# Two layer stacks with attention, recurrence and gated feed-forward blocks

A Trainium2 kernel in raw Bass, and a series of changes to it. Each change is traced through the code, then its result is given.

The kernel runs four layers of a first stack and two of a second on 256 tokens, keeping activations in SBUF and streaming weights from HBM through a ring of six slots. The SP queue loads a unit into `raw`, the scalar engine copies it to `hi`, the vector engine writes the rest to `lo`, and the tensor engine forms each `product` from three matmuls. `take` issues the splits up to four units ahead, ordered by the counts `landed`, `hi_done`, `lo_done` and `used`. In `feed_forward` each of 22 tiles goes through an up projection into banks 4 to 6, a three-tap convolution, a gate, a copy into `hid`, and a down projection accumulated in banks 0 to 3. Every order between engines is a mark, a semaphore with a count, which `Lane.wait` turns into a wait, shifted by the turn's counts inside a loop.

## The inputs

The reference program's inputs, by name, type and shape:

~~~text
x: float32 [1, 256, 1024]
mem: float32 [1, 256, 1024]
a_w_qkv: float32 [2, 1024, 1536]
a_sinks: float32 [2, 16]
a_w_o: float32 [2, 1024, 1024]
b_w_in: float32 [1, 1024, 2048]
b_conv_w: float32 [1, 4, 1024]
b_conv_b: float32 [1, 1024]
b_w_rgate: float32 [1, 4, 256, 256]
b_b_rgate: float32 [1, 1024]
b_w_igate: float32 [1, 4, 256, 256]
b_b_igate: float32 [1, 1024]
b_lambda: float32 [1, 1024]
b_w_o: float32 [1, 1024, 1024]
c_w_down: float32 [1, 1024, 704]
c_q_norm: float32 [1, 384]
c_kv_norm: float32 [1, 256]
c_w_uq: float32 [1, 384, 1536]
c_w_ukv: float32 [1, 256, 2048]
c_w_o: float32 [1, 1024, 1024]
mem_w_kv: float32 [1024, 2048]
x_w_q: float32 [4, 1024, 1024]
x_w_o: float32 [4, 1024, 1024]
f_w_up: float32 [4, 1024, 5632]
f_conv_w: float32 [4, 3, 5632]
f_conv_b: float32 [4, 5632]
f_w_down: float32 [4, 2816, 1024]
ln_g: float32 [4, 3, 1024]
ln_b: float32 [4, 3, 1024]
mem_2: float32 [1, 256, 1024]
norm_mix_2: float32 [2, 1024]
norm_mem_2: float32 [2, 1024]
norm_ffn_2: float32 [2, 1024]
w_in_fox_2: float32 [1, 1024, 2572]
b_forget_2: float32 [1, 12]
w_in_dil_2: float32 [1, 1024, 2560]
w_mem_kv_2: float32 [2, 1024, 512]
w_out_2: float32 [2, 1024, 1024]
w_up_2: float32 [2, 1024, 5632]
conv_w_2: float32 [2, 3, 5632]
conv_b_2: float32 [2, 5632]
w_down_2: float32 [2, 2816, 1024]
norm_final_2: float32 [1024]
~~~

## The kernel

This version passes the check below. Parts that the changes do not touch are left out, as marked.

~~~python
from contextlib import ExitStack, contextmanager
import concourse.bass as bass
from concourse import mybir
F32 = mybir.dt.float32
F32R = mybir.dt.float32r
ACT = mybir.ActivationFunctionType
ALU = mybir.AluOpType
AX = mybir.AxisListType.X
P = 128
SEQ = 256
TB = SEQ // P
D = 1024
KT = D // P
DEPTH = 4
DEPTH_2 = 2
ALPHA = (2.0 * DEPTH) ** 0.25
LN_EPS = 1e-5
RMS_EPS = 1e-6
FF = 2816
FT = FF // P
TAPS = 3
A_HEADS, A_KV, HD = 16, 4, 64
C_HEADS, C_NOPE, C_ROPE, C_V, C_QR, C_KVR = 8, 128, 64, 128, 384, 256
X_HEADS, X_HD = 4, 256
LRU_TAPS, LRU_C = 4, 8.0
MIX_HEADS, MEM_HEADS = 12, 4
D_MIX, D_MEMQ = MIX_HEADS * HD, MEM_HEADS * HD
UNIT = 1024
RING = 6
AHEAD = 4
BANK = 512
class Count:
    def __init__(self, prog, name, by=1):
        self.prog, self.by, self.n = prog, by, 0
        self.sem = prog.ctx.enter_context(prog.nc.semaphore(name))
    def up(self, ins):
        ins.then_inc(self.sem, self.by)
        self.n += 1
        return self.now()
    def now(self):
        return (self, self.n, self.prog.loop is not None)
    def at(self, n):
        return (self, n, self.prog.loop is not None)
class Lane:
    def __init__(self, prog, eng, name):
        self.prog, self.eng = prog, eng
        self.done = Count(prog, name)
        self.seen = {}
    def wait(self, *marks):
        for m in marks:
            if isinstance(m, list):
                self.wait(*m)
                continue
            count, n, inside = m
            if n <= 0 and not inside:
                continue
            key = (count, inside)
            if self.seen.get(key, -1) >= n:
                continue
            self.seen[key] = n
            if inside:
                i, per = self.prog.loop
                self.eng.wait_ge(count.sem, i * (per[count] * count.by) + n * count.by)
            else:
                self.eng.wait_ge(count.sem, n * count.by)
    def __call__(self, after, issue):
        self.wait(*after)
        return self.done.up(issue(self.eng))
class Program:
    def __init__(self, nc, ctx):
        self.nc, self.ctx, self.loop = nc, ctx, None
        self.pe = Lane(self, nc.tensor, "pe_done")
        self.act = Lane(self, nc.scalar, "act_done")
        self.dve = Lane(self, nc.vector, "dve_done")
        self.pool = Lane(self, nc.gpsimd, "pool_done")
        self.sp = Lane(self, nc.sync, "sp_done")
        self.lanes = [self.pe, self.act, self.dve, self.pool, self.sp]
    @contextmanager
    def repeat(self, times, per):
        start = {c: c.n for c in per}
        for lane in self.lanes:
            lane.seen = {k: v for k, v in lane.seen.items() if not k[1]}
        with self.nc.Fori(0, times) as i:
            self.loop = (i, per)
            yield i
        self.loop = None
        for c, n in per.items():
            assert c.n - start[c] == n, (c.sem, c.n - start[c], n)
            c.n = start[c] + n * times
        for lane in self.lanes:
            lane.seen = {k: v for k, v in lane.seen.items() if not k[1]}
    def sbuf(self, name, shape, dt=F32):
        return self.ctx.enter_context(self.nc.sbuf_tensor(name, shape, dt))
class Split:
    def __init__(self, prog, name, tiles):
        self.hi = prog.sbuf(name + "_hi", [P, tiles, SEQ], F32R)
        self.lo = prog.sbuf(name + "_lo", [P, tiles, SEQ], F32R)
        self.ready, self.busy = [[]] * tiles, []
class WeightStream:
    def __init__(self, prog, total):
        self.prog, self.total = prog, total
        self.raw = prog.sbuf("w_raw", [P, RING, UNIT])
        self.hi = prog.sbuf("w_hi", [P, RING, UNIT], F32R)
        self.lo = prog.sbuf("w_lo", [P, RING, UNIT], F32R)
        self.landed = [Count(prog, f"w_landed{s}", 16) for s in range(RING)]
        self.hi_done = Count(prog, "w_hi_done")
        self.lo_done = Count(prog, "w_lo_done")
        self.used = Count(prog, "w_used")
        self.next = 0
        self.split_next = 0
        self.hold = None
    def counts(self, units):
        per = {c: units // RING for c in self.landed}
        per.update({self.hi_done: units, self.lo_done: units, self.used: units})
        return per
    def skip(self, units):
        self.next += units
        self.split_next += units
    def split(self):
        v, p = self.split_next, self.prog
        self.split_next += 1
        if v >= self.total and p.loop is None:
            return
        s = v % RING
        p.act.wait(self.landed[s].at(v // RING + 1), self.used.at(v - RING + 1))
        self.hi_done.up(p.nc.scalar.copy(self.hi[:, s, :], self.raw[:, s, :]))
        p.dve.wait(self.hi_done.at(v + 1))
        self.lo_done.up(p.nc.vector.tensor_tensor(
            self.lo[:, s, :], self.raw[:, s, :], self.hi[:, s, :].bitcast(F32), ALU.subtract))
    def catch_up(self):
        last = self.next - 1 + AHEAD
        if self.hold is not None:
            last = min(last, self.hold + RING - 1)
        while self.split_next <= last:
            self.split()
    def take(self, src):
        u, p = self.next, self.prog
        self.next += 1
        s, (_, k, n) = u % RING, src.shape
        p.sp.wait(self.lo_done.at(u - RING + 1))
        self.landed[s].up(p.nc.sync.dma_start(
            self.raw[:, s, 0:k * n].rearrange("p (k n) -> p k n", k=k), src))
        self.catch_up()
        p.pe.wait(self.lo_done.at(u + 1))
        return [t[:, s, 0:k * n].rearrange("p (k n) -> p k n", k=k) for t in (self.hi, self.lo)]
def product(nc, out, stat, mov, first, last):
    nc.tensor.matmul(out, stat[0], mov[0], start=first, stop=False)
    nc.tensor.matmul(out, stat[0], mov[1], start=False, stop=False)
    return nc.tensor.matmul(out, stat[1], mov[0], start=False, stop=last)
def rows(ap, n=P):
    return ap.rearrange("(k p) n -> p k n", p=n)
class Model:
    def __init__(self, nc, ctx, t, total):
# ... lines 154 to 162 left out
        self.psum = ctx.enter_context(nc.psum_tensor("psum", [P, 8, BANK], F32))
# ... lines 164 to 204 left out
    def load(self, dst, src, after=(), count=None):
        if count is None:
            count = self.loads[self.load_turn % len(self.loads)]
            self.load_turn += 1
            self.pool.wait(count.now())
        self.pool.wait(*after)
        with self.nc.allow_non_contiguous_dma(reason="small parameter"):
            ins = self.nc.gpsimd.dma_start(dst, src)
        return count.up(ins)
    def bank(self, wide=False):
        k = self.turn % 8 if wide else 4 + self.turn % 4
        self.turn += 1
        self.pe.wait(*self.bank_free[k])
        return k
    def params(self):
# ... lines 220 to 240 left out
        at = 0
        for j, (name, parts) in enumerate(batches):
            if name is not None:
                self.col[name] = at
            r = 0
            for a in parts:
                self.load(stage[r:r + a.shape[0], j * P:(j + 1) * P], a, (), self.par_loads)
                r += a.shape[0]
            self.par_jobs.append((stage[0:r, j * P:(j + 1) * P], r, at))
            at += r
        self.par_loaded = self.par_loads.now()
    def turn_params(self):
        for src, r, at in self.par_jobs:
            k = self.bank()
            m = self.pe([self.par_loaded, self.consts],
                        lambda e: e.transpose(self.psum[:, k, 0:r], src, self.ident[0:r, 0:r]))
            m = self.act([m], lambda e: e.copy(self.par[:, at:at + r], self.psum[:, k, 0:r]))
            self.bank_free[k] = [m]
        self.par_ready = m
        self.dve.wait(m)
    def cols(self, name, off, n):
        a = self.col[name] + off
        return self.par[:, a:a + n]
    def split_out(self, dst, tiles, src, after=(), scale=None):
        hi, lo = dst.hi[:, tiles, :], dst.lo[:, tiles, :]
        m = self.act([*after, *dst.busy], lambda e: e.copy(hi, src))
        m2 = self.dve([m], lambda e: e.tensor_tensor(lo, src, hi.bitcast(F32), ALU.subtract))
        for j in range(tiles.start, tiles.stop):
            dst.ready[j] = [m2]
        return m2
    def to_features(self, src, ntiles, dst, tile0, after, gain=None, bias=None):
        banks, marks = {}, {}
        for b in range(TB):
            self.pe.wait(self.consts)
            self.pe.wait(after[b])
            for j in range(ntiles):
                if j % 2 == 0 and b == 0:
                    banks[j] = self.bank()
                k = banks[j - j % 2]
                ins = self.nc.tensor.transpose(
                    self.psum[:, k, (j % 2) * SEQ + b * P:(j % 2) * SEQ + (b + 1) * P], src(b, j), self.ident[:])
                if b == TB - 1 and (j % 2 == 1 or j == ntiles - 1):
                    marks[j - j % 2] = self.pe.done.up(ins)
        scaled = None
        for j, m in marks.items():
            k, nt = banks[j], min(2, ntiles - j)
            out = self.psum[:, k, :].rearrange("p (a n) -> p a n", a=2)
            tiles = slice(tile0 + j, tile0 + j + nt)
            if gain is None:
                self.bank_free[k] = [self.split_out(dst, tiles, out[:, 0:nt, :], [m])]
                continue
            f = self.fresh_turn % 2
            self.fresh_turn += 1
            tmp = self.fresh[:, f]
            m1 = self.act([m, *self.fresh_busy[f]], lambda e: e.activation(
                tmp[:, 0, :], out[:, 0, :], ACT.Identity, scale=gain[:, j:j + 1],
                bias=0.0 if bias is None else bias[:, j:j + 1]))
            if nt == 2:
                g = gain[:, j + 1:j + 2]
                if bias is None:
                    m1 = self.dve([m1], lambda e: e.tensor_scalar(tmp[:, 1, :], out[:, 1, :], g, None, ALU.mult))
                else:
                    m1 = self.dve([m1], lambda e: e.tensor_scalar(
                        tmp[:, 1, :], out[:, 1, :], g, bias[:, j + 1:j + 2], ALU.mult, ALU.add))
            self.bank_free[k] = [m1]
            if scaled is not None:
                self.split_scaled(dst, *scaled)
            scaled = (f, tiles, nt, m1)
        if scaled is not None:
            self.split_scaled(dst, *scaled)
    def split_scaled(self, dst, f, tiles, nt, m):
        self.fresh_busy[f] = [self.split_out(dst, tiles, self.fresh[:, f, 0:nt, :], [m])]
    def rsqrt(self, src, col, eps, after):
        r = self.norm[:, col:col + 2]
        m = self.dve(after, lambda e: e.tensor_scalar(r, src, eps, None, ALU.add))
        return self.pool([m, self.half_neg], lambda e: e.tensor_tensor(r, r, self.eps_pow[:], ALU.pow))
    def feature_out(self, out, unit, x, x0=0):
        hi, lo = unit
        n = hi.shape[1]
        for k in range(n):
            self.pe.wait(x.ready[x0 + k])
            ins = product(self.nc, out, (hi[:, k, :], lo[:, k, :]),
                          (x.hi[:, x0 + k, :], x.lo[:, x0 + k, :]), k == 0, k == n - 1)
        return ins
    def token_out(self, outs, units, x, ktiles):
        k0 = 0
        for src in units:
            hi, lo = self.w.take(src)
            kn = hi.shape[1]
            for b in range(TB):
                tb = slice(b * P, (b + 1) * P)
                for k in range(kn):
                    self.pe.wait(x.ready[k0 + k])
                    ins = product(self.nc, outs[b], (x.hi[:, k0 + k, tb], x.lo[:, k0 + k, tb]),
                                  (hi[:, k, :], lo[:, k, :]), k0 + k == 0, k0 + k == ktiles - 1)
            k0 += kn
            m = self.w.used.up(ins)
        x.busy = [m]
        return m
    def project_features(self, w, col0, tiles, dst, x, scale=None):
        j0 = 0
        if w.shape[0] == D:
            ks = [self.bank(), self.bank()]
            units = [self.w.take(rows(w)[:, :, col0 + j * P:col0 + (j + 1) * P]) for j in range(2)]
            for k in range(KT):
                self.pe.wait(x.ready[k])
                for (hi, lo), b in zip(units, ks):
                    ins = product(self.nc, self.psum[:, b, 0:SEQ], (hi[:, k, :], lo[:, k, :]),
                                  (x.hi[:, k, :], x.lo[:, k, :]), k == 0, k == KT - 1)
                    if k == KT - 1:
                        m = self.w.used.up(ins)
                        d = dst[:, ks.index(b), :]
                        if scale is None:
                            m1 = self.act([m], lambda e: e.copy(d, self.psum[:, b, 0:SEQ]))
                        else:
# ... lines 356 to 359 left out
        for j in range(j0, tiles, 2):
# ... lines 361 to 363 left out
            for a in range(nt):
                c = col0 + (j + a) * P
                unit = self.w.take(rows(w)[:, :, c:c + P])
                m = self.w.used.up(self.feature_out(out[:, a, :], unit, x))
            d = dst[:, j:j + nt, :]
            if scale is None:
                m1 = self.act([m], lambda e: e.copy(d, out[:, 0:nt, :]))
            else:
                m1 = self.act([m], lambda e: e.activation(d, out[:, 0:nt, :], ACT.Copy, scale=scale))
            self.bank_free[k] = [m1]
        x.busy = [m]
        return m1
    def project_tokens(self, w, col0, n, x):
        kn = 2 if n > 256 else 4 if n > P else KT
        ks = [self.bank() for _ in range(TB)]
        outs = [self.psum[:, k, 0:n] for k in ks]
        units = [rows(w)[:, j:j + kn, col0:col0 + n] for j in range(0, KT, kn)]
        m = self.token_out(outs, units, x, KT)
        return ks, outs, m
    def out_project(self, w, x, part_done):
        half = lambda c: [rows(w)[:, j:j + 2, c * BANK:(c + 1) * BANK] for j in range(0, KT, 2)]
        for b in range(TB):
            self.pe.wait(*self.bank_free[2 * b])
        m = self.token_out([self.psum[:, 2 * b, :] for b in range(TB)], half(0), x, KT)
        for b in range(TB):
            self.pe.wait(*self.bank_free[2 * b + 1])
        self.w.hold = self.w.next
        for b in range(TB):
            part_done(b, 0, m)
        units = [self.w.take(src) for src in half(1)]
        for b in range(TB):
            tb = slice(b * P, (b + 1) * P)
            for k in range(KT):
                hi, lo = units[k // 2]
                ins = product(self.nc, self.psum[:, 2 * b + 1, :], (x.hi[:, k, tb], x.lo[:, k, tb]),
                              (hi[:, k % 2, :], lo[:, k % 2, :]), k == 0, k == KT - 1)
                if b == TB - 1 and k % 2 == 1:
                    m = self.w.used.up(ins)
            if b < TB - 1:
                m = self.pe.done.up(ins)
            part_done(b, 1, m)
        self.w.hold = None
        x.busy = [m]
    def rope(self, src, heads, b, dst, after):
        src = src.rearrange("p (h d) -> p h d", d=HD)
        cos = self.rope_cos[:, b, :].unsqueeze(1).broadcast_to([P, heads, HD])
        sin = self.rope_sin[:, b, :].unsqueeze(1).broadcast_to([P, heads, HD])
        swap = self.swap[:, 0:heads * HD].rearrange("p (h d) -> p h d", d=HD)
        h = HD // 2
        self.dve(after, lambda e: e.tensor_tensor(dst, src, cos, ALU.mult))
        self.dve(self.swap_busy, lambda e: e.tensor_tensor(swap[:, :, 0:h], src[:, :, h:HD], sin[:, :, 0:h],
                                                           ALU.mult))
        m = self.dve([], lambda e: e.tensor_tensor(swap[:, :, h:HD], src[:, :, 0:h], sin[:, :, h:HD], ALU.mult))
        done = self.dve([m], lambda e: e.tensor_tensor(dst, dst, swap, ALU.add))
        self.swap_busy = [done]
        return m, done
    def turn_half(self, half, ntiles, dst, done):
        m = self.turn_tokens(lambda b, i: self.tok[:, b, half * BANK + i * P:half * BANK + (i + 1) * P],
                             ntiles, dst, [done])
        self.tok_half_busy[half] = self.tok_busy
        return m
    def rotated(self, w, col, n, half, dst, waiting):
        ks, outs, m = self.project_tokens(w, col, n, self.xt)
        for b in range(TB):
            read, done = self.rope(outs[b], n // HD, b, self.tok[:, b, half * BANK:half * BANK + n].rearrange(
                "p (h d) -> p h d", d=HD), [m, *self.tok_half_busy[half]])
            self.bank_free[ks[b]] = [read]
        if waiting is not None:
            self.turn_half(*waiting)
        return (half, n // P, dst, done)
    def turn_tokens(self, src, ntiles, dst, after):
        for j in range(0, ntiles, 2):
            nt = min(2, ntiles - j)
            k = self.bank()
            out = self.psum[:, k, :].rearrange("p (a n) -> p a n", a=2)
            self.pe.wait(*after)
            for a in range(nt):
                for b in range(TB):
                    ins = self.nc.tensor.transpose(out[:, a, b * P:(b + 1) * P], src(b, j + a), self.ident[:])
            m = self.pe.done.up(ins)
            m1 = self.act([m], lambda e: e.copy(dst[:, j:j + nt, :], out[:, 0:nt, :]))
            self.bank_free[k] = [m1]
        self.tok_busy = [m]
        return m1
    def attend(self, groups, per, score, value, dst, ready, scale=1.0, mask=False, row_add=None,
               sink=None):
        nc = self.nc
# ... lines 451 to 586 left out
    def norm_apply(self, b):
        m, z, mean, r = self.normed[b]
        self.normed[b] = self.dve([m], lambda e: e.tensor_scalar(z, z, mean, r, ALU.subtract, ALU.mult))
    def norm_finish(self, l, k, last=False):
        idx = l * 3 + k
        self.norm_apply(1)
        done = self.normed[1]
        if not last:
            self.to_features(lambda b, j: self.n_tok[:, b, j * P:(j + 1) * P], KT, self.xt, 0,
                             self.normed, self.cols("ln_g", idx * KT, KT), self.cols("ln_b", idx * KT, KT))
            pe_read = self.pe.done.now()
        for b in range(TB):
            z, x = self.n_tok[:, b, :], self.x_tok[:, b, :]
            m = self.pool([done, *self.rows_in], lambda e: e.tensor_tensor(x, z, self.gain_row[:], ALU.mult))
            m = self.pool([m], lambda e: e.tensor_tensor(x, x, self.bias_row[:], ALU.add))
        self.x_ready = self.row_busy = [m]
        self.n_busy = [m] if last else [m, pe_read]
    def rms(self, src, width, dst, after, col, busy=()):
        before = self.act.done.now()
        squares = self.e[:].rearrange("p a b n -> p (a b n)")
        for b in range(TB):
            m = self.act([*after, before], lambda e: e.activation(
                squares[:, b * D:b * D + width], src(b), ACT.Square,
                accum_out=self.norm[:, col + b:col + b + 1]))
        m = self.dve([m], lambda e: e.tensor_scalar(
            self.norm[:, col:col + 2], self.norm[:, col:col + 2], 1.0 / width, None, ALU.mult))
        r = self.rsqrt(self.norm[:, col:col + 2], col + 2, RMS_EPS, [m])
        for b in range(TB):
            m = self.dve([r, *busy], lambda e: e.tensor_scalar(
                dst(b), src(b), self.norm[:, col + 2 + b:col + 3 + b], None, ALU.mult))
        return m
    def log1p(self, e, s, w, after):
        m = self.dve(after, lambda v: v.tensor_scalar(w, e, 2.0, None, ALU.add))
        m = self.dve([m], lambda v: v.reciprocal(w, w))
        m = self.dve([m], lambda v: v.tensor_tensor(s, e, w, ALU.mult))
        m = self.dve([m], lambda v: v.tensor_tensor(w, s, s, ALU.mult))
        m = self.dve([m], lambda v: v.tensor_scalar(e, w, 1.0 / 15, None, ALU.mult))
        for c in (13, 11, 9, 7, 5, 3):
            m = self.dve([m], lambda v: v.scalar_tensor_tensor(e, e, 1.0 / c, w, ALU.add, ALU.mult))
        m = self.dve([m], lambda v: v.scalar_tensor_tensor(s, e, 1.0, s, ALU.add, ALU.mult))
        return self.dve([m], lambda v: v.tensor_scalar(s, s, 2.0, None, ALU.mult))
# ... lines 628 to 642 left out
    def load_mask(self, name):
        src = self.t[name]
        self.mask_in = [self.load(self.mask[:, 0:P], src[0:P, 0:P], [self.dve.done.now()]),
                        self.load(self.mask[:, P:P + SEQ], src[P:SEQ, :])]
    def sliding_attention(self, j, part_done):
# ... lines 648 to 664 left out
        for c in range(2):
            waiting = self.rotated(w, c * BANK, BANK, 1 - c, self.qt[:, 4 * c:4 * c + 4, :], waiting)
        ks, outs, m = self.project_tokens(w, 2 * BANK + kw, kw, self.xt)
        for b in range(TB):
# ... lines 669 to 672 left out
        def score(h, out):
            p0, n = (h % 2) * HD, h // (A_HEADS // A_KV)
            for b in range(TB):
                o = out(b)
                ins = nc.tensor.matmul(o, self.qt[p0:p0 + HD, h // 2, b * P:(b + 1) * P],
                                       self.kt[p0:p0 + HD, n, 0:o.shape[1]], start=True, stop=True)
            return ins
        def value(h):
            n = h // (A_HEADS // A_KV)
            return [(0, (h % 2) * HD, HD, lambda c: self.v[:, c, n * HD:(n + 1) * HD])]
# ... lines 683 to 768 left out
    def latent_attention(self, part_done):
# ... lines 770 to 844 left out
        def score(h, out):
            p0 = (h % 2) * C_ROPE
            for b in range(TB):
                tb = slice(b * P, (b + 1) * P)
                o = out(b)
                n = o.shape[1]
                nc.tensor.matmul(o, self.qt[:, h, tb], self.kt[:, h, 0:n], start=True, stop=False)
                ins = nc.tensor.matmul(o, self.qrt[p0:p0 + C_ROPE, h // 2, tb],
                                       self.krt[p0:p0 + C_ROPE, 0:n], start=False, stop=True)
            return ins
        self.attend([([2 * g, 2 * g + 1], slice(2 * g, 2 * g + 2)) for g in range(C_HEADS // 2)], 2, score,
                    lambda h: [(h % 2, 0, C_V, lambda c: self.v[:, c, h * C_V:(h + 1) * C_V])],
                    self.xt, [m1], (C_NOPE + C_ROPE) ** -0.5, mask=True)
        self.out_project(t["c_w_o"][0], self.xt, part_done)
    def cross_attention(self, l, part_done):
# ... lines 860 to 862 left out
        def score(h, out):
            for b in range(TB):
                for q in range(per_head):
                    ins = nc.tensor.matmul(out(b), self.qt[:, per_head * h + q, b * P:(b + 1) * P],
                                           self.mem_kt[:, per_head * h + q, :],
                                           start=q == 0, stop=q == per_head - 1)
            return ins
        def value(h):
            return [(q, 0, P, (lambda q: lambda c: self.mem_v[:, c, h * X_HD + q * P:h * X_HD + (q + 1) * P])(q))
                    for q in range(per_head)]
        self.attend([([h], slice(per_head * h, per_head * (h + 1))) for h in range(X_HEADS)], 1,
                    score, value, self.xt, [m, self.mem_ready], X_HD ** -0.5)
        self.out_project(t["x_w_o"][l], self.xt, part_done)
    def seed_accumulators(self):
        for k in range(4):
            self.pe.wait(self.zeros_done, *self.bank_free[k])
            self.nc.tensor.matmul(self.psum[:, k, :], self.zeros[:, 0:P], self.zeros[:], start=True,
                                  stop=False, skip_group_check=True)
    def feed_forward(self, up, down, params, silu_half):
        nc, w, psum = self.nc, self.w, self.psum
        up, down = rows(up), rows(down)
        c0 = self.col[params]
        conv, act_out = self.qt, self.kt
        hid = self.hid
        for k in range(4, 8):
            self.pe.wait(*self.bank_free[k])
        V, A = self.dve.done, self.act.done
        v0, a0 = V.n, A.n
        VT, AT = 6, 4
        def conv_tile(m, i):
            s = m % 2
            off = (lambda q: slice(c0 + q, c0 + q + 1)) if i is None else \
                  (lambda q: bass.ds(i * 2 + (c0 + q), 1))
            col = (lambda q: self.par[:, off(q)])
            out = psum[:, 4 + s, :].rearrange("p (a n) -> p a n", a=2)
            self.pe.wait(V.at(v0 + VT * (m - 2) + 4))
            if m == 0:
                out = [out[:, 0, :], psum[:, 6, 0:SEQ]]
                units = [w.take(up[:, :, half * FT * P:half * FT * P + P]) for half in range(2)]
                for k in range(KT):
                    self.pe.wait(self.xt.ready[k])
                    for half, (hi, lo) in enumerate(units):
                        ins = product(nc, out[half], (hi[:, k, :], lo[:, k, :]),
                                      (self.xt.hi[:, k, :], self.xt.lo[:, k, :]), k == 0, k == KT - 1)
                        if k == KT - 1:
                            made = w.used.up(ins)
            else:
                out = [out[:, 0, :], out[:, 1, :]]
                for half in range(2):
                    c = slice((half * FT + m) * P, (half * FT + m + 1) * P) if i is None else \
                        bass.ds(i * (2 * P) + (half * FT + m) * P, P)
                    unit = w.take(up[:, :, c])
                    made = w.used.up(self.feature_out(out[half], unit, self.xt))
            self.act.wait(made, V.at(v0 + VT * (m - 2) + 5))
            for half in range(2):
                t = half * FT + m
                base = self.act([], lambda e: e.activation(
                    conv[:, 2 * s + half, :], out[half], ACT.Identity,
                    scale=col((TAPS - 1) * 2 * FT + t), bias=col(TAPS * 2 * FT + t)))
            self.dve.wait(base)
            order = (silu_half, 1 - silu_half)
            for d in range(1, TAPS):
                for half in order:
                    t = half * FT + m
                    cv = conv[:, 2 * s + half, :]
                    self.dve([V.at(V.n - 1)] if d > 1 else [], lambda e: e.scalar_tensor_tensor(
                        cv[:, d:SEQ], out[half][:, 0:SEQ - d], col((TAPS - 1 - d) * 2 * FT + t),
                        cv[:, d:SEQ], ALU.mult, ALU.add))
            conv_done = V.now()
            sil, prod = act_out[:, s, :], act_out[:, 2 + s, :]
            ms = self.act([V.at(V.n - 1)], lambda e: e.activation(sil, conv[:, 2 * s + silu_half, :], ACT.Silu))
            mp = self.dve([ms, conv_done], lambda e: e.tensor_tensor(
                prod, sil, conv[:, 2 * s + 1 - silu_half, :], ALU.mult))
            hi, lo = hid.hi[:, s, :], hid.lo[:, s, :]
            mh = self.act([mp, made], lambda e: e.copy(hi, prod))
            return self.dve([mh], lambda e: e.tensor_tensor(lo, prod, hi.bitcast(F32), ALU.subtract))
        def down_tile(m, i, last=False):
            s = m % 2
            rowsel = slice(m, m + 1) if i is None else bass.ds(i * 2 + m, 1)
            hi, lo = w.take(down[:, rowsel, :])
            self.pe.wait(V.at(v0 + VT * (m + 1)))
            marks = []
            for b in range(TB):
                if last and b > 0:
                    marks.append(self.pe.done.up(ins))
                tb = slice(b * P, (b + 1) * P)
                for c in range(2):
                    cs = slice(c * BANK, (c + 1) * BANK)
                    mov = (hi[:, 0, cs], lo[:, 0, cs])
                    stat = (hid.hi[:, s, tb], hid.lo[:, s, tb])
                    for q, (x, y) in enumerate(((0, 0), (0, 1), (1, 0))):
                        ins = nc.tensor.matmul(psum[:, 2 * b + c, :], stat[x], mov[y], start=False,
                                               stop=last and q == 2, skip_group_check=True)
            return [*marks, w.used.up(ins)]
        self.act.wait(V.at(v0))
        conv_tile(0, None)
        per = w.counts(RING)
        per.update({V: 2 * VT, A: 2 * AT})
        with self.p.repeat((FT - 2) // 2, per) as i:
            for m in (1, 2):
                conv_tile(m, i)
                down_tile(m - 1, i)
        self.w.skip((FT - 2) // 2 * RING - RING)
        conv_tile(FT - 1, None)
        down_tile(FT - 2, None)
        m = down_tile(FT - 1, None, last=True)
        self.xt.busy = [m[-1]]
        for k in range(4, 8):
            self.bank_free[k] = [V.now()]
        return m
    def norm_to_features(self, src, gain, after):
        m = self.rms(lambda b: src[:, b, :], D, lambda b: self.n_tok[:, b, :], after, 8,
                     self.n_busy)
        self.to_features(lambda b, j: self.n_tok[:, b, j * P:(j + 1) * P], KT, self.xt, 0, [m, m], gain)
        self.n_busy = [self.pe.done.now()]
    def add_part(self, b, c, mark):
        h = self.x_tok[:, b, c * BANK:(c + 1) * BANK]
        m = self.dve([mark, *self.x_ready], lambda e: e.tensor_tensor(h, h, self.psum[:, 2 * b + c, :], ALU.add))
        self.bank_free[2 * b + c] = [m]
        if b == TB - 1 and c == 1:
            self.x_ready = [m]
    def second_memory_norm(self):
        m = self.load(self.tok[:], rows(self.t["mem_2"]), [*self.tok_busy])
        tok = lambda b: self.tok[:, b, :]
        return self.rms(tok, D, tok, [m], 12)
    def second_memory_features(self, l, done):
        self.to_features(lambda b, j: self.tok[:, b, j * P:(j + 1) * P], KT, self.xt, 0, [done, done],
                         self.cols("norms_2", (DEPTH_2 + l) * KT, KT))
        self.tok_busy = [self.pe.done.now()]
    def second_memory(self, l):
        w = self.t["w_mem_kv_2"][l]
        self.project_features(w, 0, D_MEMQ // P, self.mem_kt, self.xt)
        ks, outs, m = self.project_tokens(w, D_MEMQ, D_MEMQ, self.xt)
        for b in range(TB):
            m1 = self.act([m], lambda e: e.copy(self.mem_v[:, b, 0:D_MEMQ], outs[b]))
            self.bank_free[ks[b]] = [m1]
        self.mem_ready = m1
    def small_attention(self, heads, qt, kt, v, tile0, ready, **how):
        nc = self.nc
        extra = how.pop("extra", None)
        def score(h, out):
            p0 = (h % 2) * HD
            for b in range(TB):
                o = out(b)
                ins = nc.tensor.matmul(o, qt[p0:p0 + HD, h // 2, b * P:(b + 1) * P],
                                       kt[p0:p0 + HD, h // 2, 0:o.shape[1]], start=True, stop=extra is None)
                if extra is not None:
                    ins = extra(h, p0, o)
            return ins
        self.attend([([2 * g, 2 * g + 1], slice(tile0 + g, tile0 + g + 1)) for g in range(heads // 2)], 2,
                    score, lambda h: [(0, (h % 2) * HD, HD, lambda c: v[:, c, h * HD:(h + 1) * HD])],
                    self.xt, ready, **how)
    def values_2(self, w, col0):
        for c, n in ((0, BANK), (BANK, D_MIX - BANK)):
            ks, outs, m = self.project_tokens(w, col0 + c, n, self.xt)
            for b in range(TB):
                m1 = self.act([m], lambda e: e.copy(self.v[:, b, c:c + n], outs[b]))
                self.bank_free[ks[b]] = [m1]
        return m1
    def forgetting_attention(self):
# ... lines 1023 to 1035 left out
        H = MIX_HEADS
# ... lines 1037 to 1062 left out
        def minus_c(h, p0, out):
            return nc.tensor.matmul(out, self.ident[p0:p0 + HD, p0 + h:p0 + h + 1].broadcast_to([HD, P]),
                                    self.krt[p0:p0 + HD, 0:out.shape[1]], start=False, stop=True)
# ... lines 1066 to 1068 left out
    def dilated_attention(self):
# ... lines 1070 to 1074 left out
        for part, dst in ((0, self.qt), (1, self.kt)):
            for c, n in ((0, BANK), (BANK, D_MIX - BANK)):
                waiting = self.rotated(w, part * D_MIX + c, n, half, dst[:, c // P:(c + n) // P, :], waiting)
                half = 1 - half
        self.values_2(w, 2 * D_MIX)
        self.turn_half(*waiting)
        m = self.project_features(w, 3 * D_MIX, D_MEMQ // P, self.qrt, self.xt)
        self.small_attention(MIX_HEADS, self.qt, self.kt, self.v, 0, [m], scale=HD ** -0.5, mask=True)
    def build(self):
        t, p = self.t, self.p
        self.hid = Split(p, "hid", 2)
        self.mem_keys_values()
        self.turn_params()
        self.to_features(lambda b, j: self.x_tok[:, b, j * P:(j + 1) * P], KT, self.xt, 0, self.x_ready * 2)
        self.x_ready.append(self.pe.done.now())
        kinds = [self.sliding_attention, lambda j, f: self.recurrent_block(f),
                 lambda j, f: self.latent_attention(f)]
        for l in range(DEPTH):
            last = l == DEPTH - 1
            kinds[l % 3](l // 3, self.norm_sink(l, 0))
            self.norm_finish(l, 0)
            self.cross_attention(l, self.norm_sink(l, 1))
            self.seed_accumulators()
            self.norm_finish(l, 1)
            if last:
                mem_tok = self.second_memory_norm()
            sink = self.norm_sink(l, 2)
            m = self.feed_forward(t["f_w_up"][l], t["f_w_down"][l], ("f", l), 0)
            if last:
                self.second_memory_features(0, mem_tok)
            for b in range(TB):
                for c in range(2):
                    sink(b, c, m[b])
            self.norm_finish(l, 2, last)
        for l in range(DEPTH_2):
            self.second_memory(l)
            self.norm_to_features(self.x_tok, self.cols("norms_2", l * KT, KT), self.x_ready)
            if l % 2 == 0:
                self.forgetting_attention()
            else:
                self.dilated_attention()
            self.small_attention(MEM_HEADS, self.qrt, self.mem_kt, self.mem_v, D_MIX // P,
                                 [self.mem_ready], scale=HD ** -0.5)
            self.out_project(t["w_out_2"][l], self.xt, self.add_part)
            self.seed_accumulators()
            self.norm_to_features(self.x_tok, self.cols("norms_2", (2 * DEPTH_2 + l) * KT, KT), self.x_ready)
            if l < DEPTH_2 - 1:
                mem_tok = self.second_memory_norm()
            m = self.feed_forward(t["w_up_2"][l], t["w_down_2"][l], ("g", l), 1)
            if l < DEPTH_2 - 1:
                self.second_memory_features(l + 1, mem_tok)
            for b in range(TB):
                for c in range(2):
                    self.add_part(b, c, m[b])
        m0 = self.load(self.gain_row[:], t["norm_final_2"].partition_broadcast(P), self.row_busy)
        m = self.rms(lambda b: self.x_tok[:, b, :], D, lambda b: self.n_tok[:, b, :], self.x_ready, 8,
                     self.n_busy)
        for b in range(TB):
            z = self.n_tok[:, b, :]
            m1 = self.dve([m, m0], lambda e: e.tensor_tensor(z, z, self.gain_row[:], ALU.mult))
        self.finish(self.n_tok, [m1])
    def finish(self, src, after):
        self.units = self.w.next
        self.sp.wait(*after)
        m = self.stores.up(self.nc.sync.dma_start(rows(self.t["out"]), src[:]))
        self.sp.wait(m)
def two_stacks_kernel(nc, tensors, total_units):
    with ExitStack() as ctx:
        t = dict(tensors)
        for name in ("x", "mem", "mem_2", "out"):
            t[name] = t[name].rearrange("a s d -> (a s) d")
        model = Model(nc, ctx, t, total_units)
        model.build()
        return model.units
_INS = ["x", "mem", "a_w_qkv", "a_sinks", "a_w_o", "b_w_in", "b_conv_w", "b_conv_b", "b_w_rgate",
        "b_b_rgate", "b_w_igate", "b_b_igate", "b_lambda", "b_w_o", "c_w_down", "c_q_norm", "c_kv_norm",
# ... lines 1151 to 1154 left out
UNITS = 635
def shape_constants():
    import numpy as np
    f = np.float32
    i, j = np.arange(SEQ)[:, None], np.arange(SEQ)[None, :]
# ... lines 1160 to 1174 left out
def kernel(**inputs):
# ... lines 1176 to 1181 left out
    for name, a in [(n, inputs[n]) for n in _INS] + list(shape_constants().items()):
        a = _np.ascontiguousarray(a)
        arrays[f"in_{name}_dram"] = a
        tensors[name] = nc.dram_tensor(f"in_{name}_dram", a.shape, _mybir.dt.from_np(a.dtype),
                                       kind="ExternalInput").ap()
    tensors["out"] = nc.dram_tensor("out_0_dram", (1, SEQ, D), F32, kind="ExternalOutput").ap()
# ... lines 1188 to 1191 left out
~~~

## The check

Each version is built for the chip and then run in the instruction-level simulator with its race detector on. The run must end, and the outputs must be finite and agree with the reference within bounds. A version can fail by a data race (a PSUM bank conflict among them), a semaphore race, a deadlock, NaN or inf, wrong values, a read of memory that it has not written, or a refusal by the build. The simulator fills memory that was never written with NaN and refuses most reads of bytes that still belong to an earlier tile.

## Change 1, to the kernel above

~~~diff
--- before.py
+++ after.py
@@ -895,7 +895,8 @@
                   (lambda q: bass.ds(i * 2 + (c0 + q), 1))
             col = (lambda q: self.par[:, off(q)])
             out = psum[:, 4 + s, :].rearrange("p (a n) -> p a n", a=2)
-            self.pe.wait(V.at(v0 + VT * (m - 2) + 4))
+            if m >= 2:
+                self.pe.wait(V.at(v0 + VT * (m - 2) + 4))
             if m == 0:
                 out = [out[:, 0, :], psum[:, 6, 0:SEQ]]
                 units = [w.take(up[:, :, half * FT * P:half * FT * P + P]) for half in range(2)]
@@ -913,7 +914,10 @@
                         bass.ds(i * (2 * P) + (half * FT + m) * P, P)
                     unit = w.take(up[:, :, c])
                     made = w.used.up(self.feature_out(out[half], unit, self.xt))
-            self.act.wait(made, V.at(v0 + VT * (m - 2) + 5))
+            freed = [down_tile(m - 2, i)] if m >= 2 else []
+            self.act.wait(made)
+            if m >= 2:
+                self.act.wait(V.at(v0 + VT * (m - 2) + 5))
             for half in range(2):
                 t = half * FT + m
                 base = self.act([], lambda e: e.activation(
@@ -934,42 +938,51 @@
             mp = self.dve([ms, conv_done], lambda e: e.tensor_tensor(
                 prod, sil, conv[:, 2 * s + 1 - silu_half, :], ALU.mult))
             hi, lo = hid.hi[:, s, :], hid.lo[:, s, :]
-            mh = self.act([mp, made], lambda e: e.copy(hi, prod))
-            return self.dve([mh], lambda e: e.tensor_tensor(lo, prod, hi.bitcast(F32), ALU.subtract))
-        def down_tile(m, i, last=False):
+            mh = self.act([mp, *freed], lambda e: e.copy(hi, prod))
+            self.dve([mh], lambda e: e.tensor_tensor(lo, prod, hi.bitcast(F32), ALU.subtract))
+        def down_tile(m, i):
             s = m % 2
             rowsel = slice(m, m + 1) if i is None else bass.ds(i * 2 + m, 1)
             hi, lo = w.take(down[:, rowsel, :])
             self.pe.wait(V.at(v0 + VT * (m + 1)))
-            marks = []
             for b in range(TB):
-                if last and b > 0:
-                    marks.append(self.pe.done.up(ins))
-                tb = slice(b * P, (b + 1) * P)
                 for c in range(2):
-                    cs = slice(c * BANK, (c + 1) * BANK)
-                    mov = (hi[:, 0, cs], lo[:, 0, cs])
-                    stat = (hid.hi[:, s, tb], hid.lo[:, s, tb])
-                    for q, (x, y) in enumerate(((0, 0), (0, 1), (1, 0))):
-                        ins = nc.tensor.matmul(psum[:, 2 * b + c, :], stat[x], mov[y], start=False,
-                                               stop=last and q == 2, skip_group_check=True)
-            return [*marks, w.used.up(ins)]
+                    ins = down_part(s, (hi, lo), b, c, False)
+            return w.used.up(ins)
+        def down_part(s, unit, b, c, last):
+            cs, tb = slice(c * BANK, (c + 1) * BANK), slice(b * P, (b + 1) * P)
+            stat = (hid.hi[:, s, tb], hid.lo[:, s, tb])
+            for x, y in ((0, 0), (0, 1), (1, 0)):
+                ins = nc.tensor.matmul(psum[:, 2 * b + c, :], stat[x], unit[y][:, 0, cs], start=False,
+                                       stop=last and x == 1, skip_group_check=True)
+            return ins
         self.act.wait(V.at(v0))
         conv_tile(0, None)
+        conv_tile(1, None)
         per = w.counts(RING)
         per.update({V: 2 * VT, A: 2 * AT})
         with self.p.repeat((FT - 2) // 2, per) as i:
-            for m in (1, 2):
+            for m in (2, 3):
                 conv_tile(m, i)
-                down_tile(m - 1, i)
         self.w.skip((FT - 2) // 2 * RING - RING)
-        conv_tile(FT - 1, None)
-        down_tile(FT - 2, None)
-        m = down_tile(FT - 1, None, last=True)
-        self.xt.busy = [m[-1]]
+        w.hold = w.next
+        units = [w.take(down[:, m:m + 1, :]) for m in (FT - 2, FT - 1)]
+        marks = []
+        for b in range(TB):
+            for c in range(2):
+                for m in (FT - 2, FT - 1):
+                    self.pe.wait(V.at(v0 + VT * (m + 1)))
+                    ins = down_part(m % 2, units[m - FT + 2], b, c, m == FT - 1)
+                    if b == TB - 1 and c == 1:
+                        marks.append(w.used.up(ins))
+                if b < TB - 1 or c == 0:
+                    marks.append(self.pe.done.up(ins))
+        w.hold = None
+        marks = [marks[0:2], [marks[2], marks[4]]]
+        self.xt.busy = [marks[-1][-1]]
         for k in range(4, 8):
             self.bank_free[k] = [V.now()]
-        return m
+        return marks
     def norm_to_features(self, src, gain, after):
         m = self.rms(lambda b: src[:, b, :], D, lambda b: self.n_tok[:, b, :], after, 8,
                      self.n_busy)
@@ -1104,7 +1117,7 @@
                 self.second_memory_features(0, mem_tok)
             for b in range(TB):
                 for c in range(2):
-                    sink(b, c, m[b])
+                    sink(b, c, m[b][c])
             self.norm_finish(l, 2, last)
         for l in range(DEPTH_2):
             self.second_memory(l)
@@ -1125,7 +1138,7 @@
                 self.second_memory_features(l + 1, mem_tok)
             for b in range(TB):
                 for c in range(2):
-                    self.add_part(b, c, m[b])
+                    self.add_part(b, c, m[b][c])
         m0 = self.load(self.gain_row[:], t["norm_final_2"].partition_broadcast(P), self.row_busy)
         m = self.rms(lambda b: self.x_tok[:, b, :], D, lambda b: self.n_tok[:, b, :], self.x_ready, 8,
                      self.n_busy)
~~~

The change moves each `down_tile` into the `conv_tile` two steps later, issues two conv tiles before the loop, and interleaves the last two down tiles by output bank. Two things are to be checked: whether every unit that `split` awaits on `landed` inside the loop is loaded by some `take`, also in the last `feed_forward`, and whether `hid` is rewritten only after `down_tile(m - 2)` has read it.

The `take` of unit u issues every split up to u + 4. With `UNITS` = 635 the last `feed_forward` has units 569 to 634. Tiles 0 and 1 take 569 to 572, the (22 - 2) // 2 = 10 turns take six each, 573 to 632, and the tail takes 633 and 634.

In the last turn the take of 631, tile 21's second up half, issues split 635. `split` returns early only when `p.loop is None`, so the scalar engine waits on `landed[635 % 6]`, slot 5, for a unit that is never taken. Behind that wait stand tile 21's `base`, `Silu` and copy. The vector engine waits for `hi_done` of the same split, so `V` stops, and the tensor engine parks in the tail on `V.at(v0 + VT * (m + 1))` for tile 21. The SP queue ends its loads with 634.

For `hid`, the copy waits for `freed`, raised by the last matmul of `down_tile(m - 2)`. Matmuls complete in program order (the Trainium skill, "TensorE: Matmul & The Clock Gate"), so that place holds, but the wait on slot 5 is never met.

Verdict: it deadlocks.

Result: the version deadlocked.

~~~text
DeadlockException: Deadlock detected!
simulate(): machine quiescent with 42 timeline(s) still parked — deadlock:
  core 0 I-15263: parked on SemWait { wait: SyncWait { sync_type: semaphore, id: 110, ant_name: Some("w_landed5"), wait_mode: sem_ge_reg, wait_value: None, wait_reg: Some("Activation_tmp_14982") }, receive_overhead_ns: 8 }
  core 0 I-15267: parked on SemWait { wait: SyncWait { sync_type: semaphore, id: 111, ant_name: Some("w_hi_done"), wait_mode: sem_ge_reg, wait_value: None, wait_reg: Some("DVE_tmp_15264") }, receive_overhead_ns: 7 }
  core 0 I-15308: parked on DeviceAcquire { device: Engine { engine: Activation, component: WAIT_STAGE }, role: OTHER, parts: DeviceParts { mask: 65535, mode: 0 } }
[cut]
~~~

## Change 2, to the kernel above

~~~diff
--- before.py
+++ after.py
@@ -895,7 +895,8 @@
                   (lambda q: bass.ds(i * 2 + (c0 + q), 1))
             col = (lambda q: self.par[:, off(q)])
             out = psum[:, 4 + s, :].rearrange("p (a n) -> p a n", a=2)
-            self.pe.wait(V.at(v0 + VT * (m - 2) + 4))
+            if m >= 2:
+                self.pe.wait(V.at(v0 + VT * (m - 2) + 4))
             if m == 0:
                 out = [out[:, 0, :], psum[:, 6, 0:SEQ]]
                 units = [w.take(up[:, :, half * FT * P:half * FT * P + P]) for half in range(2)]
~~~

The change makes the tensor engine's wait on `V` at the head of `conv_tile` conditional on `m >= 2`, where `m` is the printed index and not the turn's tile number. Two things are to be checked: whether bank 5 of `psum` has been fully read before each loop turn's `conv_tile(1, i)` writes it, and whether tiles 0 and 1 find their banks free through `bank_free`.

In turn i, `conv_tile(1, i)` writes tile 2i + 1 into bank 5, which held tile 2i - 1. A tile raises `V` six times: four `scalar_tensor_tensor` reads of `out`, the product, the `lo` subtraction. They follow the scalar reads through `self.dve.wait(base)`, and the last bank read of tile 2i - 1 is count v0 + 12i - 2. The tensor queue has already passed `down_tile(1, i - 1)`, whose `V.at(v0 + VT * (m + 1))` stands at v0 + 12 + 12(i - 1) = v0 + 12i. That exceeds the count needed, so bank 5 is read out.

Tile 0 writes banks 4 and 6, and turn 0's tile 1 writes bank 5. `feed_forward` opens with `self.pe.wait(*self.bank_free[k])` for banks 4 to 7. The `to_features` call before it takes four banks by `4 + self.turn % 4`, each of 4 to 7 once. Each `bank_free[k]` holds the vector op on the second half, which itself waits for the scalar read of the first. These marks cover every reader, and the wait kept for `m >= 2` is unchanged.

Verdict: it passes the check.

Result: the version passed the check.

## Change 3, to the kernel above

~~~diff
--- before.py
+++ after.py
@@ -280,36 +280,30 @@
                 ins = self.nc.tensor.transpose(
                     self.psum[:, k, (j % 2) * SEQ + b * P:(j % 2) * SEQ + (b + 1) * P], src(b, j), self.ident[:])
                 if b == TB - 1 and (j % 2 == 1 or j == ntiles - 1):
-                    marks[j - j % 2] = self.pe.done.up(ins)
-        scaled = None
-        for j, m in marks.items():
-            k, nt = banks[j], min(2, ntiles - j)
-            out = self.psum[:, k, :].rearrange("p (a n) -> p a n", a=2)
-            tiles = slice(tile0 + j, tile0 + j + nt)
-            if gain is None:
-                self.bank_free[k] = [self.split_out(dst, tiles, out[:, 0:nt, :], [m])]
-                continue
-            f = self.fresh_turn % 2
-            self.fresh_turn += 1
-            tmp = self.fresh[:, f]
-            m1 = self.act([m, *self.fresh_busy[f]], lambda e: e.activation(
-                tmp[:, 0, :], out[:, 0, :], ACT.Identity, scale=gain[:, j:j + 1],
-                bias=0.0 if bias is None else bias[:, j:j + 1]))
-            if nt == 2:
-                g = gain[:, j + 1:j + 2]
-                if bias is None:
-                    m1 = self.dve([m1], lambda e: e.tensor_scalar(tmp[:, 1, :], out[:, 1, :], g, None, ALU.mult))
-                else:
-                    m1 = self.dve([m1], lambda e: e.tensor_scalar(
-                        tmp[:, 1, :], out[:, 1, :], g, bias[:, j + 1:j + 2], ALU.mult, ALU.add))
-            self.bank_free[k] = [m1]
-            if scaled is not None:
-                self.split_scaled(dst, *scaled)
-            scaled = (f, tiles, nt, m1)
-        if scaled is not None:
-            self.split_scaled(dst, *scaled)
-    def split_scaled(self, dst, f, tiles, nt, m):
-        self.fresh_busy[f] = [self.split_out(dst, tiles, self.fresh[:, f, 0:nt, :], [m])]
+                    m = self.evacuate(k, j % 2 + 1, j - j % 2, dst, tile0, self.pe.done.up(ins), gain, bias)
+        return m
+    def evacuate(self, k, nt, j, dst, tile0, m, gain, bias):
+        out = self.psum[:, k, :].rearrange("p (a n) -> p a n", a=2)
+        tiles = slice(tile0 + j, tile0 + j + nt)
+        if gain is None:
+            m = self.split_out(dst, tiles, out[:, 0:nt, :], [m])
+            self.bank_free[k] = [m]
+            return m
+        f = self.fresh_turn % 2
+        self.fresh_turn += 1
+        tmp = self.fresh[:, f]
+        for a in range(nt):
+            g = gain[:, j + a:j + a + 1]
+            if bias is None:
+                m1 = self.dve([m, *self.fresh_busy[f]], lambda e: e.tensor_scalar(
+                    tmp[:, a, :], out[:, a, :], g, None, ALU.mult))
+            else:
+                m1 = self.dve([m, *self.fresh_busy[f]], lambda e: e.tensor_scalar(
+                    tmp[:, a, :], out[:, a, :], g, bias[:, j + a:j + a + 1], ALU.mult, ALU.add))
+        self.bank_free[k] = [m1]
+        m2 = self.split_out(dst, tiles, tmp[:, 0:nt, :], [m1])
+        self.fresh_busy[f] = [m2]
+        return m2
     def rsqrt(self, src, col, eps, after):
         r = self.norm[:, col:col + 2]
         m = self.dve(after, lambda e: e.tensor_scalar(r, src, eps, None, ALU.add))
@@ -403,6 +397,7 @@
                 m = self.pe.done.up(ins)
             part_done(b, 1, m)
         self.w.hold = None
+        self.w.catch_up()
         x.busy = [m]
     def rope(self, src, heads, b, dst, after):
         src = src.rearrange("p (h d) -> p h d", d=HD)
~~~

The change evacuates each bank in `to_features` as soon as its transposes are issued, applies gain and bias on the vector engine alone, and calls `catch_up` after `out_project` clears `hold`. Two things are to be checked: whether the splits issued by that `catch_up` wait only on `landed` and `used` counts that can still arrive, and whether each `fresh` buffer is rewritten only after `split_out` has read it.

Let N be the first unit of `half(1)`. While `hold` is N, `last` is capped at N + 5, where four takes leave the splits. With `hold` cleared, `next - 1 + AHEAD` is N + 7, so `catch_up` issues splits N + 6 and N + 7. They wait for `used` counts N + 1 and N + 2, raised by matmuls already issued in the `b == TB - 1` pass on units already split. Their loads belong to the next stage: `feed_forward` takes 66 units, and `cross_attention` takes eight in `project_features` before its own `out_project`. The SP queue holds those takes only for `lo_done` N + 1 and N + 2, splits issued earlier, so both counts arrive.

A `fresh` buffer is written by `tensor_scalar` after `self.fresh_busy[f]`, the mark of the `lo` subtraction. That subtraction reads `tmp` and waits for the scalar copy that also reads it, so both readers are done. With a gain, `bank_free[k]` is the later of two vector reads, on a strict FIFO queue (the Trainium skill, "PSUM — Partial Sum Buffer"). `turn_params` made the vector engine wait for `par`, so gain and bias are ready.

Verdict: it passes the check.

Result: the version passed the check.

## Change 4, to the kernel above

~~~diff
--- before.py
+++ after.py
@@ -913,7 +913,10 @@
                         bass.ds(i * (2 * P) + (half * FT + m) * P, P)
                     unit = w.take(up[:, :, c])
                     made = w.used.up(self.feature_out(out[half], unit, self.xt))
-            self.act.wait(made, V.at(v0 + VT * (m - 2) + 5))
+            freed = [down_tile(m - 2, i)] if m >= 2 else []
+            self.act.wait(made)
+            if m >= 2:
+                self.act.wait(V.at(v0 + VT * (m - 2) + 5))
             for half in range(2):
                 t = half * FT + m
                 base = self.act([], lambda e: e.activation(
@@ -934,42 +937,54 @@
             mp = self.dve([ms, conv_done], lambda e: e.tensor_tensor(
                 prod, sil, conv[:, 2 * s + 1 - silu_half, :], ALU.mult))
             hi, lo = hid.hi[:, s, :], hid.lo[:, s, :]
-            mh = self.act([mp, made], lambda e: e.copy(hi, prod))
-            return self.dve([mh], lambda e: e.tensor_tensor(lo, prod, hi.bitcast(F32), ALU.subtract))
-        def down_tile(m, i, last=False):
+            mh = self.act([mp, *freed], lambda e: e.copy(hi, prod))
+            self.dve([mh], lambda e: e.tensor_tensor(lo, prod, hi.bitcast(F32), ALU.subtract))
+        def down_tile(m, i):
             s = m % 2
             rowsel = slice(m, m + 1) if i is None else bass.ds(i * 2 + m, 1)
             hi, lo = w.take(down[:, rowsel, :])
             self.pe.wait(V.at(v0 + VT * (m + 1)))
-            marks = []
             for b in range(TB):
-                if last and b > 0:
-                    marks.append(self.pe.done.up(ins))
-                tb = slice(b * P, (b + 1) * P)
                 for c in range(2):
-                    cs = slice(c * BANK, (c + 1) * BANK)
-                    mov = (hi[:, 0, cs], lo[:, 0, cs])
-                    stat = (hid.hi[:, s, tb], hid.lo[:, s, tb])
-                    for q, (x, y) in enumerate(((0, 0), (0, 1), (1, 0))):
-                        ins = nc.tensor.matmul(psum[:, 2 * b + c, :], stat[x], mov[y], start=False,
-                                               stop=last and q == 2, skip_group_check=True)
-            return [*marks, w.used.up(ins)]
+                    ins = down_part(s, (hi, lo), b, c, False)
+            return w.used.up(ins)
+        def down_part(s, unit, b, c, last):
+            cs, tb = slice(c * BANK, (c + 1) * BANK), slice(b * P, (b + 1) * P)
+            stat = (hid.hi[:, s, tb], hid.lo[:, s, tb])
+            for x, y in ((0, 0), (0, 1), (1, 0)):
+                ins = nc.tensor.matmul(psum[:, 2 * b + c, :], stat[x], unit[y][:, 0, cs], start=False,
+                                       stop=last and x == 1, skip_group_check=True)
+            return ins
         self.act.wait(V.at(v0))
         conv_tile(0, None)
+        conv_tile(1, None)
         per = w.counts(RING)
         per.update({V: 2 * VT, A: 2 * AT})
-        with self.p.repeat((FT - 2) // 2, per) as i:
-            for m in (1, 2):
+        turns = (FT - 4) // 2
+        with self.p.repeat(turns, per) as i:
+            for m in (2, 3):
                 conv_tile(m, i)
-                down_tile(m - 1, i)
-        self.w.skip((FT - 2) // 2 * RING - RING)
+        w.skip((turns - 1) * RING)
+        conv_tile(FT - 2, None)
         conv_tile(FT - 1, None)
-        down_tile(FT - 2, None)
-        m = down_tile(FT - 1, None, last=True)
-        self.xt.busy = [m[-1]]
+        w.hold = w.next
+        units = [w.take(down[:, m:m + 1, :]) for m in (FT - 2, FT - 1)]
+        marks = []
+        for b in range(TB):
+            for c in range(2):
+                for m in (FT - 2, FT - 1):
+                    self.pe.wait(V.at(v0 + VT * (m + 1)))
+                    ins = down_part(m % 2, units[m - FT + 2], b, c, m == FT - 1)
+                    if b == TB - 1 and c == 1:
+                        marks.append(w.used.up(ins))
+                if b < TB - 1 or c == 0:
+                    marks.append(self.pe.done.up(ins))
+        w.hold = None
+        marks = [marks[0:2], [marks[2], marks[4]]]
+        self.xt.busy = [marks[-1][-1]]
         for k in range(4, 8):
             self.bank_free[k] = [V.now()]
-        return m
+        return marks
     def norm_to_features(self, src, gain, after):
         m = self.rms(lambda b: src[:, b, :], D, lambda b: self.n_tok[:, b, :], after, 8,
                      self.n_busy)
@@ -1104,7 +1119,7 @@
                 self.second_memory_features(0, mem_tok)
             for b in range(TB):
                 for c in range(2):
-                    sink(b, c, m[b])
+                    sink(b, c, m[b][c])
             self.norm_finish(l, 2, last)
         for l in range(DEPTH_2):
             self.second_memory(l)
@@ -1125,7 +1140,7 @@
                 self.second_memory_features(l + 1, mem_tok)
             for b in range(TB):
                 for c in range(2):
-                    self.add_part(b, c, m[b])
+                    self.add_part(b, c, m[b][c])
         m0 = self.load(self.gain_row[:], t["norm_final_2"].partition_broadcast(P), self.row_busy)
         m = self.rms(lambda b: self.x_tok[:, b, :], D, lambda b: self.n_tok[:, b, :], self.x_ready, 8,
                      self.n_busy)
~~~

The change runs `down_tile` two tiles behind `conv_tile`, peels two conv tiles at each end of a shorter loop, and gives each output bank its own mark. Two things are to be checked: whether `turns` and `skip` keep `next` and `split_next` on the units really loaded and split, and whether `hid` is rewritten only after the matmuls of `down_tile(m - 2)` have read it.

Tiles 0 and 1 take four units. A turn runs two tiles of two up units and one down unit, six in all, which is `RING`. `turns` is (22 - 4) // 2 = 9, covering tiles 2 to 19. The traced body moves `next` and `split_next` by 6 each and `skip` adds 8 * 6 = 48, together 54 = 9 * 6. Tiles 20 and 21 take six more and the tail two: 4 + 54 + 6 + 2 = 66 = 3 * 22. The last turn's splits reach four units past the loop, and eight are still to be taken. Splits at or past `total` after the loop return early, so no split waits for a unit that is never loaded.

`down_tile(m - 2)` reads slot m % 2 of `hid` in twelve matmuls and raises `used` on the last. Matmuls complete in program order (the Trainium skill, "TensorE: Matmul & The Clock Gate"), and the copy into `hi` waits for `freed`; the `lo` write waits for `mh`. Tiles 0 and 1 wait for `made`, which follows every earlier `hid` read on the tensor queue. Each output bank's mark follows its tile 21 matmuls.

Verdict: it passes the check.

Result: the version passed the check.

## Change 5, on top of change 4

~~~diff
--- before.py
+++ after.py
@@ -895,7 +895,8 @@
                   (lambda q: bass.ds(i * 2 + (c0 + q), 1))
             col = (lambda q: self.par[:, off(q)])
             out = psum[:, 4 + s, :].rearrange("p (a n) -> p a n", a=2)
-            self.pe.wait(V.at(v0 + VT * (m - 2) + 4))
+            if m >= 2:
+                self.pe.wait(V.at(v0 + VT * (m - 2) + 4))
             if m == 0:
                 out = [out[:, 0, :], psum[:, 6, 0:SEQ]]
                 units = [w.take(up[:, :, half * FT * P:half * FT * P + P]) for half in range(2)]
@@ -1119,7 +1120,7 @@
                 self.second_memory_features(0, mem_tok)
             for b in range(TB):
                 for c in range(2):
-                    sink(b, c, m[b][c])
+                    sink(b, c, m[b])
             self.norm_finish(l, 2, last)
         for l in range(DEPTH_2):
             self.second_memory(l)
@@ -1140,7 +1141,7 @@
                 self.second_memory_features(l + 1, mem_tok)
             for b in range(TB):
                 for c in range(2):
-                    self.add_part(b, c, m[b][c])
+                    self.add_part(b, c, m[b])
         m0 = self.load(self.gain_row[:], t["norm_final_2"].partition_broadcast(P), self.row_busy)
         m = self.rms(lambda b: self.x_tok[:, b, :], D, lambda b: self.n_tok[:, b, :], self.x_ready, 8,
                      self.n_busy)
~~~

The change guards the tensor engine's wait on `V` in `conv_tile` with `m >= 2`, and passes `sink` and `add_part` the list `m[b]` instead of the single mark `m[b][c]`. Two things are to be checked: whether a list given as a mark makes the reader wait for the last matmul into bank `2 * b + c`, and whether tiles 0 and 1 need no wait on `V`.

`feed_forward` returns `marks` as two lists. `m[0]` holds the `pe.done` marks raised after tile 21's last matmul into banks 0 and 1. `m[1]` holds the one for bank 2 and the final `used` mark, raised on the last matmul into bank 3. `add_part` puts its mark into the list given to `self.dve`, and `Lane.__call__` hands it to `wait`, where `if isinstance(m, list)` calls `self.wait(*m)`. `x.ready[k]` is a list handled the same way. A lane given `m[b]`, from `sink` or `add_part`, thus waits for both banks of block b, including `2 * b + c`. All four marks sit on instructions issued earlier, so the longer wait ends.

Tiles 0 and 1 write banks 4, 6 and 5. Before them `self.pe.wait(*self.bank_free[k])` runs for banks 4 to 7. `to_features`, called just before with `KT` = 8 tiles, took those four banks once each and stored the vector read of the second half, which waits for the scalar read of the first. Those readers are finished, so counts v0 - 8 and v0 - 2 add nothing; tiles from 2 on keep their wait.

Verdict: it passes the check.

Result: the version passed the check.
